# A change to a kernel

A Trainium2 kernel in Tile. Each change is traced through the code before it is run; then its result is given, and at the end why.

## The inputs

From the reference program:

~~~python
D_MODEL = 1024
BATCH = 1
SEQ = 1024
DEPTH = 2
GRID_W = 64
N_MIXERS = 2
NA_HEADS = 16
NA_HEAD_DIM = D_MODEL // NA_HEADS
NA_KH = 8
NA_KW = 16
DA_HEADS = 8
DA_HEAD_DIM = D_MODEL // (2 * DA_HEADS)
Q_BLOCK = 128
T5_BUCKETS = 32
T5_MAX_DIST = 128
D_FF = 2816
CONV_WIDTH = 3
PLE_DIM = 256
N_NORMS = 5
N_A_LAYERS = (DEPTH + 1) // 2
N_B_LAYERS = DEPTH // 2
EPS = 1e-6
kernel_name = "hybrid_natten_diffattn_convglu_encoder"
_drawn_inputs = setup_inputs
def setup_inputs(seed: int = 0) -> dict:
    key = jax.random.key(seed)
    ks = jax.random.split(key, 20)
    f32 = jnp.float32
    D, F = D_MODEL, D_FF
    nrm = lambda k, s: jax.random.normal(k, s, f32)
    return {
        'x': nrm(ks[0], (BATCH, SEQ, D)),
        'p': nrm(ks[1], (DEPTH, BATCH, SEQ, PLE_DIM)),
        'norm_g': 1.0 + 0.05 * nrm(ks[2], (DEPTH, N_NORMS, D)),
        'na_w_qkv': nrm(ks[3], (N_A_LAYERS, D, 3 * D)) * D ** -0.5,
        'na_rpb': 0.1 * nrm(ks[4], (N_A_LAYERS, NA_HEADS, 2 * NA_KH - 1, 2 * NA_KW - 1)),
        'na_w_o': nrm(ks[5], (N_A_LAYERS, D, D)) * D ** -0.5,
        'da_w_qkv': nrm(ks[6], (N_B_LAYERS, D, 3 * D)) * D ** -0.5,
        'da_lambda': 0.1 * nrm(ks[7], (N_B_LAYERS, 4, DA_HEAD_DIM)),
        'da_subln_g': 1.0 + 0.05 * nrm(ks[8], (N_B_LAYERS, 2 * DA_HEAD_DIM)),
        'da_w_o': nrm(ks[9], (N_B_LAYERS, D, D)) * D ** -0.5,
        't5_table': 0.1 * nrm(ks[10], (T5_BUCKETS, DA_HEADS)),
        'ffn_w_in': nrm(ks[11], (DEPTH, D, 2 * F)) * D ** -0.5,
        'ffn_conv_w': nrm(ks[12], (DEPTH, CONV_WIDTH, F)) * CONV_WIDTH ** -0.5,
        'ffn_conv_b': 0.02 * nrm(ks[13], (DEPTH, F)),
        'ffn_w_out': nrm(ks[14], (DEPTH, F, D)) * F ** -0.5,
        'ple_w_gate': nrm(ks[15], (DEPTH, D, D)) * D ** -0.5,
        'ple_w_proj': nrm(ks[16], (DEPTH, PLE_DIM, D)) * PLE_DIM ** -0.5,
    }
def setup_inputs(seed=0):
    import zlib
    import numpy as np
    out = dict(_drawn_inputs(seed))
    spreads = {}
    factors = {'t5_table': 3.679, 'ffn_conv_b': 3.834}
    for name, (base, spread) in spreads.items():
        noise = np.random.default_rng([zlib.crc32(name.encode()), seed]).standard_normal(out[name].shape)
        drawn = base * np.exp(spread * noise) if base else spread * noise
        out[name] = __import__('jax').numpy.asarray(drawn.astype(out[name].dtype))
    for name, factor in factors.items():
        out[name] = (out[name] * factor).astype(out[name].dtype)
    return out
~~~

## The kernel

This version passes the check below. Parts that the changes do not touch are left out, as marked.

~~~python
import math
from contextlib import ExitStack
import concourse.bass as bass
import concourse.tile as tile
from concourse import mybir
from concourse._compat import with_exitstack
F32 = mybir.dt.float32
F32R = mybir.dt.float32r
AF = mybir.ActivationFunctionType
ALU = mybir.AluOpType
PSUM = bass.MemoryType.PSUM
DRAM = bass.MemoryType.DRAM
ENG = mybir.EngineType
P = 128
D = 1024
SEQ = 1024
NT = SEQ // P
KT = D // P
# ... lines 19 to 21 left out
KEYS = 3 * P
# ... lines 23 to 29 left out
RPITCH = 31
CW = 31 * RPITCH
RW = 1440
FW = 2 * SEQ - 1
TW = FW - P + 1
BIG = 1e30
class Begun:
    def __init__(self, trunk, layer, X):
        self.trunk, self.layer, self.X = trunk, layer, X
        self.A = [trunk.weights_of(layer, 0)]
        self.o = [{k: trunk.operand(self.A[0][k]) for k in ("A11", "A12")}, {}]
        self.begun = []
    def weight(self, f, k):
        self.o[f][k] = self.trunk.operand(self.A[f][k])
    def weights(self):
        k = self.trunk
        k.spare = k.page(k.r1, "r1", (P, 8, 512))
        self.S = k.spare[:, :4].rearrange("p (f s) (k n) -> p f s k n", f=2, k=4)
        self.A.append(k.weights_of(self.layer, 1, k.spare[:, 6:].rearrange("p a (k n) -> p (a k) n", k=4)))
        self.weight(1, "A11")
    def one(self, f):
        k = self.trunk
        ps = k.bank(k.pj)
        k.product(ps, self.o[f]["A11"], self.X["B11"], True)
        self.begun.append([self.A[f], self.S[:, f], ps, k.spare[:, 4 + f], None, None])
    def copy(self, f):
        ps, p1 = self.begun[f][2:4]
        self.trunk.nc.scalar.activation(p1, ps, AF.Copy)
    def two(self, f):
        self.trunk.product(self.begun[f][2], self.o[f]["A12"], self.X["B21"], False)
    def sum1(self, f):
        A, S = self.A[f], self.S[:, f]
        self.trunk.nc.vector.tensor_tensor(out=S[:, 0], in0=A["A21"], in1=A["A22"], op=ALU.add)
    def sum2(self, f):
        A, S = self.A[f], self.S[:, f]
        self.trunk.nc.vector.tensor_tensor(out=S[:, 1], in0=S[:, 0], in1=A["A11"], op=ALU.subtract)
    def high(self, f, s):
        k = self.trunk
        o = k.page(k.ws, "ws", (P, 2, 4, P), F32R)
        k.high(self.S[:, f, s], o[:, 0])
        self.begun[f][5 - s] = o
# ... lines 71 to 76 stand in the diff
        self.i, self.out, self.taps = ins, out, taps or {}
        pool = lambda name, bufs, **k: ctx.enter_context(tc.tile_pool(name=name, bufs=bufs, reuse_waits="tile", **k))
        self.const = pool("const", 1)
        self.small = pool("small", 4)
        self.raw = pool("raw", 3)
        self.ws = pool("ws", 4)
        self.r1 = pool("r1", 4)
        self.r2 = pool("r2", 4)
        self.pj = pool("pj", 2, space=PSUM)
        self.tr = pool("tr", 2, space=PSUM)
        self.dram = pool("dram", 1, space=DRAM)
        self.n = 0
    def uid(self, s):
        self.n += 1
        return f"{s}_{self.n}"
    def page(self, pool, tag, shape=(P, D), dt=F32, **k):
        return pool.tile(list(shape), dt, tag=tag, name=self.uid(tag), **k)
    def col(self, tag):
        return self.small.tile([P, 1], F32, tag=tag, name=self.uid(tag))
    def bank(self, pool=None):
        return (pool or self.tr).tile([P, 512], F32, tag="b1", name=self.uid("b1"))
    def scratch(self, name, shape):
        if name in self.taps:
            return self.taps[name]
        return self.dram.tile(list(shape), F32, tag=name, name=name)
    def high(self, src, hi):
        return self.nc.scalar.activation(hi, src, AF.Copy).ins
    def low(self, src, hi, lo):
        return self.nc.vector.tensor_tensor(out=lo, in0=src, in1=hi.bitcast(F32), op=ALU.subtract).ins
    def split(self, src, hi, lo, scale=None):
        nc = self.nc
        if scale is None:
            return self.high(src, hi), self.low(src, hi, lo)
        nc.scalar.activation(hi, src, AF.Copy, scale=scale)
        nc.vector.scalar_tensor_tensor(
            out=lo, in0=src, scalar=scale, in1=hi.bitcast(F32), op0=ALU.mult, op1=ALU.subtract
        )
    def behind(self, later, first):
        why = mybir.DependencyInfo(mybir.DependencyClass.NoSync, mybir.DependencyReason.DATA)
        for a in later:
            for b in first:
                if a.engine == b.engine:
                    self.tc.add_manual_dep(a, b.name, why, reason="order")
    def load_split(self, src, shape=(P, D), dst=None, scale=None):
        raw = self.page(self.raw, "raw", shape)
        self.asked = self.nc.sync.dma_start(raw, src).ins
# ... lines 123 to 126 left out
        self.did = self.split(raw, hi, lo, scale)
        return hi, lo
    def mm3(self, out, sta, mov, first, last, onto=False):
        mm = self.nc.tensor.matmul
        mm(out, sta[0], mov[0], start=first, stop=False, skip_group_check=onto)
        mm(out, sta[0], mov[1], start=False, stop=False, skip_group_check=onto)
        mm(out, sta[1], mov[0], start=False, stop=last, skip_group_check=onto)
    def rstd(self, src, junk, tag="ss"):
        ss = self.col(tag)
        self.squared = self.nc.scalar.activation(junk, src, AF.Square, scale=D**-0.5, accum_out=ss).ins
        self.nc.vector.tensor_single_scalar(out=ss, in_=ss, scalar=EPS, op=ALU.add)
# ... lines 138 to 147 left out
    def transposed(self, h, put, pool=None, groups=(0, 1)):
        for g in groups:
            put(g, self.turned(h, g, pool))
# ... lines 151 to 201 left out
    def put_hT(self, hT, t, unblock=False):
        def put(g, ps):
            hi, lo = hT[0][g], hT[1][g]
            if unblock:
                v = lambda a: a.rearrange("p k (r c i) -> p k r c i", r=ROWS, c=NB)[:, :, :, t, :]
                self.split(ps.rearrange("p k (r i) -> p k r i", r=ROWS), v(hi), v(lo))
            else:
                self.split(ps, hi[:, :, t * P : t * P + P], lo[:, :, t * P : t * P + P])
# ... lines 210 to 212 left out
    def proj(self, w, hT, dst, tb, a=0, b=512):
        for kt in range(KT):
            self.mm3(
                dst[:, a:b], (w[0][:, kt, :], w[1][:, kt, :]), self.hT_of(hT, kt, slice(tb * 512 + a, tb * 512 + b)),
                kt == 0, kt == KT - 1,
            )
            yield
    def project(self, w, hT, dst, tb, a=0, b=512):
        for _ in self.proj(w, hT, dst, tb, a, b):
            pass
    def wblock(self, src):
        return self.load_split(src, (P, KT, P))
    def first_weights(self, layer):
        W = self.i["qkv"][layer]
        return self.wblock(W[KT]), self.wblock(W[0])
    def head_pages(self):
        A, B = (self.page(self.r2, "r2", (P, 4, SEQ), F32R) for _ in range(2))
        return [A[:, 0], A[:, 1]], [A[:, 2], A[:, 3]], [B[:, 0], B[:, 1]], B
    own = [slice(0, 64), slice(64, 128)]
    def put_keys(self, ps, s, KH, KL, maps=(0, 1)):
# ... lines 233 to 249 left out
    def qkv_stream(self, layer, hT, x, first, mid):
        nc = self.nc
        W = self.i["qkv"][layer]
        if layer == 0:
            begun, wv = first
        else:
            wk, wq = first
        values = lambda: None
        for j in range(KT):
            if layer == 1:
                A = self.page(self.r2, "r2", (P, 4, SEQ), F32R)
            else:
                Q, KH, KL, B = self.head_pages() if j else begun
# ... lines 263 to 273 left out
            def queries(tb):
                s = slice(tb * 512, tb * 512 + 512)
                ps = self.bank(self.pj)
                for kt, _ in enumerate(self.proj(wq, hT, ps, tb)):
                    if j == 0 and tb == 0:
                        mid(kt)
                    yield
                if layer == 1:
                    self.split(ps, A[:, 0, s], A[:, 1, s], -0.125)
                else:
                    self.put_queries(ps, s, Q)
            if j or layer:
                yield from keys(0)
                if j == 0:
                    yield from queries(0)
                yield from keys(1)
                wv = self.wblock(W[2 * KT + j])
                if j > 0:
                    yield from queries(0)
                yield from queries(1)
            self.qk[j] = (Q, KH, KL) if layer == 0 else A
            if j == KT - 1:
                emb = self.embeddings(layer)
                next(emb)
            if j + 1 < KT:
                wk = self.wblock(W[KT + j + 1])
                if layer == j == 0:
                    self.behind(self.did, self.entered)
            if layer == 0:
                v = B[:, 2:4].rearrange("p a (t m w) -> p (a t) m w", t=4, m=2)
                def put(g, t):
                    o, t = v[:, 4 * g : 4 * g + 4], t.rearrange("p k (m w) -> p k m w", m=2)
                    self.split(t, o[:, :, :, 0:64], o[:, :, :, 64:128])
            else:
                v = self.page(x, "v", (P, KT, P))
                def put(g, t):
                    nc.scalar.activation(v[:, 4 * g : 4 * g + 4], t, AF.Copy)
            vT = self.page(self.raw, "raw")
            tables = self.da_tables() if j == layer == 0 else None
            for tb in range(2):
                ps = self.bank(self.pj)
                for kt, _ in enumerate(self.proj(wv, hT, ps, tb)):
                    if tables and tb == 0 and kt > 3:
                        next(tables)
                    if tb == 1 and kt == (4, 7)[layer]:
                        self.transposed(vT, put, groups=(0,))
                        self.v[2 * j] = v
                    yield
                nc.scalar.activation(vT[:, tb * 512 : tb * 512 + 512], ps, AF.Copy)
            if j + 1 < KT:
                wq = self.wblock(W[j + 1])
            if layer == 0:
                if j == 0:
                    self.lam()
                self.da_skew(j)
            def values(j=j, v=v, vT=vT, put=put):
                self.transposed(vT, put, groups=(1,))
                self.v[2 * j + 1] = v
        yield
        values()
        self.last_rows(layer)
        yield from emb
# ... lines 336 to 356 stand in the diff
        f = R.rearrange("q w -> (q w)")
        dst = bass.AP(f.tensor, f.offset + 8 * RPITCH, [[CI * RW + RPITCH, ROWS], [RW + 1, CI], [1, 465]])
        nc.sync.dma_start(dst, self.i["na_rpb"][h].partition_broadcast(P))
        S = self.page(x, "shift", (P, 16, RPITCH), bufs=1)
        o = 15 * RPITCH + 7
        nc.sync.dma_start(S.rearrange("p a b -> p (a b)")[:, 0 : CW - o], R[:, o:CW])
        B = self.page(x, "bias", (P, 896))
        for a, nb, k0 in ((0, 3, 0), (384, 2, 8), (640, 2, 0)):
            v = lambda w: w[:, a : a + nb * P].rearrange("p (b r i) -> p b r i", b=nb, r=ROWS)
            s = S[:, :, k0 : k0 + nb * CI].rearrange("p r (b i) -> p b r i", b=nb)
            nc.gpsimd.tensor_tensor(out=v(B), in0=v(self.mask), in1=s, op=ALU.subtract)
        return B
    def softmax_pre(self, s, bias, e):
        nc = self.nc
        mn = self.col("mn")
        nc.vector.tensor_tensor_reduce(
            out=e, in0=s, in1=bias, scale=1.0, scalar=3e38, op0=ALU.add, op1=ALU.min, accum_out=mn
# ... lines 374 to 377 left out
    def na_scores(self, x, n):
# ... lines 379 to 381 left out
        Q, KH, KL = self.qk[j]
        if g == 0:
            self.bias = self.na_bias(x, 2 * j + m)
        E = self.page(x, "E", (P, 2, KEYS))
        first = []
        for u in range(2):
# ... lines 388 to 390 left out
            first.append(k0)
            ba = 384 if c == 0 else 640 if c == NB - 1 else 0
            s = self.ps.tile([P, 512], F32, tag="s", name=self.uid("s"))
            q, ks = Q[m][:, c * P : c * P + P], slice(k0 * P, k1 * P)
            mm(s[:, :nk], q, KH[m][:, ks], start=True, stop=False)
            mm(s[:, :nk], q, KL[m][:, ks], start=False, stop=True)
            e = E[:, u, :nk]
# ... lines 398 to 402 left out
        if g > 0:
            blocks.append((2 * g - 1, 0))
        if g < 3:
            blocks.append((2 * g + 2, 1))
        self.chunk[n] = E, first, blocks
    def na_turn(self, x, n, g):
        E, first, blocks = self.chunk[n]
        t = self.bank()
        part = blocks[4 * g : 4 * g + 4]
        for i, (kb, u) in enumerate(part):
            ka = (kb - first[u]) * P
            self.nc.tensor.transpose(t[:, i * P : i * P + P], E[:, u, ka : ka + P], self.ident)
        c = n % 4 * 2
        places = [3 * kb + c + u - kb + 1 for kb, u in part]
# ... lines 417 to 420 left out
    def na_values(self, x, n, oT):
# ... lines 422 to 434 left out
        for i, (kb, c, w) in enumerate(steps):
            out, at = o[:, c % 4 * P : (c % 4 + w) * P], 3 * kb + c - kb + 1
# ... lines 437 to 452 left out
    def na(self, hT, oT, first, mid):
        nc = self.nc
        N = 4 * N_HEADS
        with self.tc.tile_pool(name="xa0", bufs=2, reuse_waits="tile") as x, \
# ... lines 457 to 473 left out
            self.tick(3 / 6)
            for n in range(N + 2):
# ... lines 476 to 478 left out
                if n - 2 == N - 9:
                    self.jobs[:0] = self.after_values
                    self.after_values = []
                self.tick(0.3)
                if n + 1 < N:
                    self.need(self.qk, (n + 1) // 8)
                    self.na_scores(x, n + 1)
                self.tick(0.3)
                if n < N:
                    self.na_turn(x, n, 0)
                self.tick(0.2)
                if n < N:
                    self.na_turn(x, n, 1)
                self.tick(0.2)
            self.drain()
    def da_tables(self):
        nc = self.nc
        t = self.page(self.r2, "r2", (32, 2, 2048))
# ... lines 497 to 500 left out
        for c in range(4):
            s = slice(c * 512, min(c * 512 + 512, FW))
            ps = self.bank()[:D_HEADS, : s.stop - s.start]
            nc.tensor.matmul(ps, tab, hot[:, s], start=True, stop=True)
            nc.scalar.activation(f[:, s], ps, AF.Copy)
            if c < 3:
                yield
        self.t5 = self.dram.tile([D_HEADS, FW], F32, tag="t5f", name="t5f")
        nc.sync.dma_start(self.t5, f)
        self.skewed = []
        yield
    def da_skew(self, h):
        W = FW + P
        R = self.dram.tile([P, W], F32, tag=f"t5s{h}", name=f"t5s{h}")
        flat = R.rearrange("q w -> (q w)")
        dst = bass.AP(flat.tensor, flat.offset, [[W + 1, P], [1, FW]])
        copy = self.nc.sync.dma_start(dst, self.t5[h].partition_broadcast(P)).ins
        self.behind([copy], [self.asked])
        self.skewed.append(R)
    def da_scores(self, x, n):
        nc = self.nc
        h, t = n // NT, n % NT
        A = self.qk[h]
        if t == 0:
            self.T = self.page(x, "T", (P, TW))
            nc.sync.dma_start(self.T, self.skewed[h][:, P - 1 : P - 1 + TW])
        s = [self.ps.tile([P, 1024], F32, tag="s", name=self.uid("s")) for _ in range(2)]
        q = slice(t * P, t * P + P)
        for half in range(2):
            w = slice(half * 512, half * 512 + 512)
            for z, (a, b) in enumerate(((0, 2), (0, 3), (1, 2))):
                for m in range(2):
# ... lines 533 to 539 stand in the diff
        c = self.col("c")
        nc.vector.reciprocal(c, sm)
        nc.vector.scalar_tensor_tensor(out=c, in0=r0, scalar=c, in1=self.neglam, op0=ALU.mult, op1=ALU.mult)
        nc.vector.reciprocal(r0, r0)
        done = nc.vector.scalar_tensor_tensor(out=w, in0=e[1], scalar=c, in1=w, op0=ALU.mult, op1=ALU.add).ins
        self.job(self.exp, done)
    def da_turn(self, x, n, g):
        nc = self.nc
        w, r0 = self.chunk[n][:2]
        if g == 0:
            self.chunk[n] = w, r0, self.page(x, "wT", (P, KT, P))
        wT = self.chunk[n][2]
        t = self.bank()
        for k in range(4):
            c = (4 * g + k) * P
            nc.tensor.transpose(t[:, k * P : k * P + P], w[:, c : c + P], self.ident)
        t = t.rearrange("p (k t) -> p k t", k=4)
        if g == 0:
            self.turned_w = nc.scalar.activation(wT[:, 0:4], t, AF.Copy).ins
        else:
            self.job(self.turned_w, nc.vector.tensor_copy(wT[:, 4:8], t).ins)
    def da_values(self, x, n):
        nc = self.nc
        V = self.v[2 * (n // NT)]
        _, r0, wT = self.chunk[n]
        b = self.bank()
        o = b[:, :P]
        for k in range(KT):
            nc.tensor.matmul(o, wT[:, k], V[:, k], start=k == 0, stop=k == KT - 1)
# ... lines 569 to 571 left out
        nc.vector.tensor_scalar(out=r, in0=r, scalar1=1.0 / P, scalar2=EPS, op0=ALU.mult, op1=ALU.add)
# ... lines 573 to 575 left out
    def da_out(self, x, n, oT):
        nc = self.nc
        h, t = n // NT, n % NT
        b, os = self.chunk.pop(n)
        tr = b[:, P : 2 * P]
        nc.tensor.transpose(tr, os, self.ident)
        cols = slice(t * P, t * P + P)
        if h == D_HEADS - 1:
            if t == 0:
                self.opage = self.page(self.raw, "raw")
            nc.scalar.activation(self.opage[:, cols], tr, AF.Copy, scale=self.subg)
        else:
            ot = self.page(x, "ot", (P, P))
            nc.scalar.activation(ot, tr, AF.Copy, scale=self.subg)
            nc.sync.dma_start(oT[h][:, cols], ot)
    def da(self, hT, oT, first, mid):
        N = NT * D_HEADS
# ... lines 593 to 604 stand in the diff
                    self.need(self.v, (n - 1) // NT * 2 + 1)
                    self.da_values(x, n - 1)
                if n + 1 < N:
                    self.need(self.qk, (n + 1) // NT)
                    self.da_scores(x, n + 1)
                if n == N:
                    self.drain()
                if n < N:
                    self.da_turn(x, n, 0)
                self.tick(0.34)
                if n < N:
                    self.da_turn(x, n, 1)
                self.tick(0.16)
                if n > 0:
                    self.da_out(x, n - 1, oT)
                self.tick(0.5)
    def psum(self, name, bufs):
        return self.tc.tile_pool(name=self.uid("ps" + name), bufs=bufs, space=PSUM, reuse_waits="tile")
    def resident(self, pool, tag, src, scale):
        rows = []
        parts = [self.page(pool, tag, (P, 4, D), F32R) for _ in range(2)]
        for kt in range(KT):
            if kt == 2:
                yield
            if kt == 4:
                parts = [self.page(pool, tag, (P, 4, D), F32R) for _ in range(2)]
            raw = self.page(self.ws, "ws") if kt < 2 else self.page(self.raw, "raw")
            self.nc.sync.dma_start(raw, src[kt * P : kt * P + P])
            rows.append(tuple(a[:, kt % 4] for a in parts))
            self.split(raw, *rows[kt], scale[:, kt : kt + 1])
        yield rows
    def last_rows(self, layer):
        nc = self.nc
        src = self.i[("na_w_o", "da_w_o")[layer]]
        self.W, self.part0 = [], None
        page = lambda dt=F32R: self.page(self.r1, "r1", (P, 4, D), dt)
        pages = [page(), page(), page(F32)]
        raw = {}
        def load(kt):
            if kt < 4:
                raw[kt] = pages[2][:, kt]
            else:
                raw[kt] = self.page(self.raw, "raw")
            nc.sync.dma_start(raw[kt], src[kt * P : kt * P + P])
        def row(kt):
            if kt == 4:
                del pages[2]
                pages.extend([page(), page()])
            hi, lo = pages[2 * (kt // 4) : 2 * (kt // 4) + 2]
            parts = hi[:, kt % 4], lo[:, kt % 4]
            did = self.split(raw.pop(kt), *parts)
            self.W.append(parts)
            if kt == 4:
                raw["part"] = self.part_raw(layer, 0)
            if kt == 5:
                load(6)
            return did
        def part():
            self.part0 = self.part_of(raw.pop("part"))
            load(7)
            return self.did
        for kt in range(6):
            load(kt)
        self.jobs += [lambda kt=kt: row(kt) for kt in range(6)] + [part, None] + [lambda kt=kt: row(kt) for kt in (6, 7)]
        if layer == 1:
            def second():
                self.part1 = self.out_part(layer, SECOND)
                return self.did
            self.part1 = None
            self.jobs += [None, second]
    def job(self, act, dve):
        if self.jobs:
            todo = self.jobs.pop(0)
            if todo:
                self.behind(todo(), (act, dve))
    def hurry(self):
        todo = self.jobs.pop(0)
        if todo:
            todo()
    def row(self, kt):
        while len(self.W) <= kt:
            self.hurry()
        return self.W[kt]
    def times(self, out, sta, mov, first=True):
        for _ in self.times_steps(out, sta, mov, first):
            pass
    def times_steps(self, out, sta, mov, first=True, last=True):
        mm = self.nc.tensor.matmul
        n = len(sta)
        for k, ((sh, sl), (wh, wl)) in enumerate(zip(sta, mov)):
            for z, (a, b) in enumerate(((sh, wh), (sh, wl), (sl, wh))):
                for half in range(len(out)):
                    w = slice(half * 512, half * 512 + 512)
                    mm(out[half], a, b[:, w], start=first and k + z == 0, stop=last and k == n - 1 and z == 2)
                if z == 0:
                    yield
            yield
    def part_raw(self, layer, t):
        raw = self.page(self.raw, "raw", (P, KT - 1, P))
        self.nc.sync.dma_start(raw, self.oT[layer][: KT - 1, :, t * P : t * P + P].rearrange("j p t -> p j t"))
        return raw
    def part_of(self, raw):
        hi, lo = self.page(self.ws, "ws", (P, KT, P), F32R), self.page(self.ws, "ws", (P, KT, P), F32R)
        self.did = self.split(raw, hi[:, : KT - 1], lo[:, : KT - 1])
# ... lines 709 to 711 left out
    def first_out(self):
        while self.part0 is None:
            self.hurry()
        hi, lo = self.part0
        m = [self.bank(self.pj), self.bank(self.pj)]
        yield
        yield from self.times_steps(
            m, [(hi[:, k], lo[:, k]) for k in range(KT - 1)], (self.row(k) for k in range(KT - 1)), last=False
        )
        self.row(KT - 1)
        self.out0 = hi, lo, m
    def second_out(self):
        while self.part1 is None:
            self.hurry()
        hi, lo = self.part1
        m = self.ps.tile([P, D], F32, tag="s", name=self.uid("m"))
        m = [m[:, :512], m[:, 512:]]
        yield from self.times_steps(m, [(hi[:, k], lo[:, k]) for k in range(KT - 1)], self.W, last=False)
        self.out1 = hi, lo, m
    def mix_out(self, layer, x_in, x1):
        nc = self.nc
        sub = ALU.subtract
        X = {k: self.page(self.r2, "r2", (P, 2, 4, 512), F32R) for k in ("B11", "T2", "B21", "T1")}
        self.xl = self.tc.tile_pool(name=f"xl{layer}", bufs=1, reuse_waits="tile", side="right")
        xl = self.xl.__enter__()
        with ExitStack() as pools:
            x = pools.enter_context(self.tc.tile_pool(name=f"xb{layer}", bufs=2, reuse_waits="tile"))
# ... lines 739 to 742 left out
            W, last = self.W, self.opage
# ... lines 744 to 749 left out
            def load(t, xi=None, part=None):
                hi, lo = part or self.out_part(layer, t)
                self.split(last[:, t * P : t * P + P], hi[:, KT - 1], lo[:, KT - 1])
                return hi, lo, xi or load_x(t)
            with self.tc.manual_schedule(engines={ENG.SP}):
                second = self.out_part(layer, order[1]) if layer == 0 else self.out1[:2]
# ... lines 756 to 760 left out
            def of(a, t):
                if layer == 0:
                    return a.rearrange("p k (r c i) -> p k r c i", r=ROWS, c=NB // 2)[:, :, :, t % 4, :]
                return a[:, :, t % 4 * P : t % 4 * P + P]
# ... lines 765 to 767 left out
            tt = nc.vector.tensor_tensor
            def grid(a):
                return a.rearrange("p k (r i) -> p k r i", r=ROWS) if layer == 0 else a
            def sums(h):
                return [grid(h[:, w : w + 512].rearrange("p (k t) -> p k t", k=4)) for w in (0, 512)]
# ... lines 773 to 781 left out
            def put(t, h):
                t1, t2 = sums(h)
                def of_group(g, ps):
                    if t < 4:
                        self.split(grid(ps), *both(("B11", "B21")[g], t))
                        if g == 1:
                            self.high(grid(ps), of(b21, t))
                    elif g == 0:
                        sum_t1(t, ps, t1)
                        self.high(grid(ps), of(b12, t))
                        self.split(t1, *both("T1", t))
                    else:
                        self.high(grid(ps), of(b22, t))
                        sum_t2(t, t1, t2)
                        self.split(t2, *both("T2", t))
                        sum_t3(t), sum_t4(t, t2)
                return of_group
            def product_of(n, t, amid=None):
                hi, lo, xi = ready.pop(0)
                part = [(hi[:, k], lo[:, k]) for k in range(KT)]
# ... lines 802 to 903 left out
    def weights_of(self, layer, f, second=None):
        raw = []
# ... lines 906 to 910 left out
    def operand(self, src, pool=None):
        o = self.page(self.ws, "ws", (P, 2, 4, P), F32R) if pool is None else self.page(pool, "wa", (P, 2, 4, P), F32R, bufs=4)
        self.did = self.split(src, o[:, 0], o[:, 1])
        return o
# ... lines 915 to 919 left out
    def gated(self, layer, X, spill, spare):
        nc = self.nc
        sub, add = ALU.subtract, ALU.add
        cw = lambda k, f: self.convw[:, layer, k, f : f + 1]
        S, Z = self.spare[:, :4].rearrange("p s (k n) -> p s k n", k=4), self.spare[:, 4:]
# ... lines 925 to 951 left out
        with self.tc.tile_pool(name=f"xd{layer}", bufs=1, reuse_waits="tile") as y, self.psum("c", 2) as pc:
            tt, act, pool = nc.vector.tensor_tensor, nc.scalar.activation, nc.gpsimd.tensor_tensor
# ... lines 954 to 958 left out
            class Block:
                def __init__(b, f, begun=None):
                    b.f, b.begun = f, begun is not None
                    if b.begun:
                        b.A, b.T, b.pa, b.p1, s2, s1 = begun
                        b.o = {"S2": s2, "S1": s1}
                    else:
                        b.A, b.T, b.o = self.weights_of(layer, f), S, {}
                    b.v, b.c = vs[f % 2], cvs[f % 3]
                def at(b, s):
                    n = int(s[1]) - 1
                    return b.T[:, n % 2 if b.begun else n]
                def sum(b, s, tt=tt):
# ... lines 972 to 974 left out
                    of = lambda k: b.A[k] if k in b.A else b.at(k)
                    tt(out=b.at(s), in0=of(x), in1=of(y), op=op)
                def part(b, *keys):
                    for k in keys:
                        own = b.begun or k not in ("A11", "A12", "S3")
                        b.o[k] = self.operand(b.A[k] if k in b.A else b.at(k), y if own else None)
# ... lines 981 to 1090 left out
            for f in range(FT):
# ... lines 1092 to 1116 left out
                p, c, t1, t2 = f // 2, b.c, slice(0, 512), slice(512, 1024)
# ... lines 1118 to 1127 left out
    def mixed(self, layer, f_acc, spill, spare, ps):
        nc = self.nc
        sub, add = ALU.subtract, ALU.add
# ... lines 1131 to 1137 left out
        self.turns = 0
        def quadrant(n, q):
            c = min(2, NP - 2 * n)
            if (n, q) not in loaded:
                loaded.add((n, q))
                src = w[:, 2 * n : 2 * n + c, q // 2, q % 2 * 512 : q % 2 * 512 + 512]
# ... lines 1144 to 1147 left out
        def product(ps, key, mov, first, read=()):
            for n in range((NP + 1) // 2):
                c = min(2, NP - 2 * n)
                raw = self.page(self.raw, "raw", (P, 2, 512))
                asked.append(nc.sync.dma_start(raw[:, :c], spill[key][2 * n : 2 * n + c].rearrange("n p t -> p n t")).ins)
                b = mov(n)
                for i in range(c):
                    at = self.turns % 4
# ... lines 1156 to 1176 left out
        c11, c12 = [f_acc[t][:, :512] for t in range(4)], [f_acc[t][:, 512:] for t in range(4)]
# ... lines 1178 to 1180 left out
        def sums(out, ps, b):
            return [nc.vector.tensor_tensor(out=out[t], in0=ps[t], in1=b[t], op=add).ins for t in range(4)]
# ... lines 1183 to 1200 left out
    def embed(self, layer, f_acc, x, x1, x3, product, ps):
        nc = self.nc
        last = layer == 1
        next(product)
        hT = None if last else self.hT_pages(self.r1, "r1")
# ... lines 1206 to 1208 left out
        h, part, e, opened = [None] * NT, [None] * NT, [None] * NT, []
# ... lines 1210 to 1220 left out
        def turn(t, pool=None):
            hi, lo = part[t] = [self.page(self.ws, "ws", (P, KT, P), F32R) for _ in range(2)]
            self.transposed(h[t], lambda g, ps: self.split(ps, hi[:, 4 * g : 4 * g + 4], lo[:, 4 * g : 4 * g + 4]), pool)
# ... lines 1224 to 1235 left out
        def to_next(t, groups=(0, 1)):
            self.transposed(e[t], self.put_hT(hT, t), self.pj if t < NT - 2 else None, groups)
        def mid(k):
# ... lines 1239 to 1243 left out
        for n, _ in enumerate(product):
# ... lines 1245 to 1249 left out
        W = next(gates)
# ... lines 1251 to 1274 left out
    def embeddings(self, layer):
        nc = self.nc
        a = self.page(self.r2, "r2", (P, 2, 2, SEQ), F32R)
        b = self.page(self.r2, "r2", (P, 2, 2, D), F32R)
        load = []
        for o, src in ((a, self.i["pT"]), (b, self.i["ple_w_proj"])):
            for k in range(2):
                load.append((src[layer][k * P : k * P + P], (o[:, k, 0], o[:, k, 1])))
        raws, done = [], []
        def begin(pool, tag):
            raws.append(self.page(pool, tag))
            nc.sync.dma_start(raws[-1], load[len(raws) - 1][0])
        def job(n):
            did = self.split(raws[n], *load[n][1])
            if len(raws) < len(load):
                begin(self.raw, "raw")
            done.append(n)
            return did
        for p, t in ((self.raw, "raw"), (self.ws, "ws"), (self.ws, "ws"))[: 3 if layer == 0 else 1]:
            begin(p, t)
        todo = [lambda n=n: job(n) for n in range(4)]
        self.jobs += todo[: 2 if layer == 0 else 4]
        self.after_values = [] if layer else todo[2:]
        yield
        assert not self.after_values
        while len(done) < len(load):
            self.hurry()
        for t in range(NT):
            s = slice(t * P, t * P + P)
            e = self.page(self.ws, "ws")
            for half in range(2):
                w = slice(half * 512, half * 512 + 512)
                o = self.bank(self.pj)
                for k in range(2):
                    self.mm3(o, (a[:, k, 0, s], a[:, k, 1, s]), (b[:, k, 0, w], b[:, k, 1, w]), k == 0, k == 1)
                    yield
                nc.scalar.activation(e[:, w], o, AF.Copy)
            nc.sync.dma_start(self.pp[layer][s], e)
    def enter(self, hT):
        hs = [self.page(self.r2, "r2", (P, 4, D)) for _ in range(2)]
        first = Q, KH, KL, _ = self.head_pages()
        W = self.i["qkv"][0]
        nc = self.nc
        with self.tc.tile_pool(name="xe", bufs=1, reuse_waits="tile") as x, \
             self.tc.manual_schedule(engines={ENG.SP, ENG.Activation, ENG.DVE}):
            def load(t):
                xs.append(self.page(x, "x", bufs=NT))
                self.nc.sync.dma_start(xs[t], self.rows_of(self.i["x"], t, True))
            def block(src):
                raw = self.page(self.raw, "raw", (P, KT, P))
# ... lines 1325 to 1341 left out
            def turn(t):
                self.transposed(hs[t // 4][:, t % 4], self.put_hT(hT, t))
# ... lines 1344 to 1355 left out
            def put(n):
                s = slice(n * 512, n * 512 + 512)
                return (lambda m: self.put_keys(banks[0], s, KH, KL, (m,))), (lambda: self.put_queries(banks[1], s, Q))
            xs, sums, banks = [], [], [None, None]
            row, ones, g0 = self.page(x, "row", (1, D)), self.page(x, "ones", (1, P)), self.page(x, "g0")
# ... lines 1361 to 1365 left out
            wk = block(W[KT])
            load(2), load(3)
            wq = block(W[0])
            for t in range(4, NT):
                load(t)
            wv = block(W[2 * KT])
# ... lines 1372 to 1376 left out
            wk = parts(wk)
# ... lines 1378 to 1381 left out
            wq = parts(wq)
# ... lines 1383 to 1408 left out
            wv = parts(wv)
# ... lines 1410 to 1413 left out
    def run(self):
# ... lines 1415 to 1421 left out
        hT = self.hT_pages(self.r1, "r1")
        self.constants()
        first, mid = self.enter(hT)
        self.late_constants()
        for n in range(2):
            if n == 1:
                first = self.first_weights(1)
            (self.na, self.da)[n](hT, self.oT[n], first, mid)
            X = self.mix_out(n, x_in[n], x1[n])
# ... lines 1431 to 1433 left out
            with self.tc.tile_pool(name=f"xc{n}", bufs=1, reuse_waits="tile") as x, \
                 self.tc.tile_pool(name=f"xe{n}", bufs=1, reuse_waits="tile") as y:
# ... lines 1436 to 1440 left out
                hT, mid = next(begun)
@with_exitstack
def trunk_kernel(ctx, tc, ins, out, taps=None):
    trunk = Trunk(ctx, tc, ins, out, taps)
    with tc.manual_schedule(engines={mybir.EngineType.PE}):
        trunk.run()
def lay_out(x, p, norm_g, na_w_qkv, na_rpb, na_w_o, da_w_qkv, da_lambda, da_subln_g, da_w_o, t5_table,
# ... lines 1448 to 1456 left out
    mid = row_ok & (kc >= ci) & (kc < ci + 16)
# ... lines 1458 to 1484 left out
def kernel(**inputs):
# ... lines 1486 to 1490 left out
    ins = {n[3:]: nc.dram_tensor(n, a.shape, mybir.dt.from_np(a.dtype), kind="ExternalInput").ap() for n, a in arrays.items()}
# ... lines 1492 to 1496 left out
~~~

## The check

Each version is built for the chip and then run in the instruction-level simulator with its race detector on. The run must end, and the outputs must be finite and agree with the reference within bounds. A version can fail by a data race, a semaphore race, a deadlock, NaN or inf, wrong values, a read of memory that it has not written, or a refusal by the build. The simulator fills memory that was never written with NaN and refuses most reads of bytes that still belong to an earlier tile. Tile gives a tile its slot at its first write; tiles of one tag take their slots in the order in which the code first writes them, while other ready work may be reordered; a deadlock over slots is found when the kernel is built.

## Change 1, to the kernel above

~~~diff
--- before.py
+++ after.py
@@ -71,6 +71,78 @@
         return o
     def low(self, f, s, o):
         self.trunk.low(self.S[:, f, s], o[:, 0], o[:, 1])
+PAIRS = [("kq", 1), ("kq", 2), ("v", 2), ("kq", 3), ("kq", 4), ("v", 4), ("kq", 5), ("kq", 6), ("v", 6), ("kq", 7)]
+PRODUCTS = (
+    ("A11", "B11", 0), ("S2", "T2", 1), ("A12", "B21", 0), ("S3", "T3", 1), ("S1", "T1", 2), ("A22", "T4", 1), ("S4", "B22", 2),
+)
+class Pair:
+    def __init__(self, trunk, W, room, kind, j):
+        self.trunk, self.room, self.kind, self.j = trunk, room, kind, j
+        self.src = (W[KT + j], W[j]) if kind == "kq" else (W[2 * KT + j], W[2 * KT + j + 1])
+        self.A, self.o, self.ps = {}, {}, {}
+    def load(self, n):
+        k = self.trunk
+        w = k.page(k.raw, "raw", (P, KT, P))
+        k.nc.sync.dma_start(w, self.src[n])
+        self.A[f"A{n + 1}1"], self.A[f"A{n + 1}2"] = w[:, :4], w[:, 4:]
+    def sums(self):
+        A, tt = self.A, self.trunk.nc.gpsimd.tensor_tensor
+        S = lambda n: self.room[:, n].rearrange("p (k n) -> p k n", k=4)
+        A["S1"], A["S2"], A["S3"], A["S4"] = (S(n) for n in range(4))
+        tt(out=A["S1"], in0=A["A21"], in1=A["A22"], op=ALU.add)
+        tt(out=A["S2"], in0=A["S1"], in1=A["A11"], op=ALU.subtract)
+        tt(out=A["S3"], in0=A["A11"], in1=A["A21"], op=ALU.subtract)
+        tt(out=A["S4"], in0=A["A12"], in1=A["S2"], op=ALU.subtract)
+    def operand(self, q):
+        k = PRODUCTS[q][0]
+        self.o[k] = self.trunk.operand(self.A[k])
+    def begin(self, x):
+        k = self.trunk
+        if self.kind == "kq":
+            self.h = k.page(k.r2, "r2", (P, 4, SEQ), F32R)
+        else:
+            self.h = [k.page(x, "v", (P, KT, P), bufs=3) for _ in range(2)]
+    def bank(self, n, q):
+        first = n not in self.ps
+        if first:
+            self.ps[n] = self.trunk.bank(self.trunk.pj)
+        return self.ps[n], first
+    def out(self, row, half, src, turns, turn, wait):
+        k, j = self.trunk, self.j
+        if self.kind == "v":
+            turns.append([wait, turn(self.h[row], half, src, 2 * (j + row) + half)])
+            return
+        s = slice(half * 512, half * 512 + 512)
+        if row:
+            k.split(src, self.h[:, 0, s], self.h[:, 1, s], -0.125)
+        else:
+            k.split(src, self.h[:, 2, s], self.h[:, 3, s])
+    def put(self, q, turns, turn):
+        nc, ps = self.trunk.nc, self.ps
+        tt, act = nc.vector.tensor_tensor, nc.scalar.activation
+        c11, p1, u, w, c5 = (self.room[:, n] for n in (1, 4, 5, 6, 7))
+        if q == 0:
+            act(p1, ps[0], AF.Copy)
+        elif q == 1:
+            tt(out=u, in0=ps[1], in1=p1, op=ALU.add)
+        elif q == 2:
+            if self.kind == "v":
+                act(c11, ps[0], AF.Copy)
+            self.out(0, 0, c11 if self.kind == "v" else ps[0], turns, turn, 3)
+        elif q == 3:
+            tt(out=w, in0=ps[1], in1=p1, op=ALU.add)
+        elif q == 4:
+            act(c5, ps[2], AF.Copy)
+            nc.gpsimd.tensor_tensor(out=w, in0=w, in1=c5, op=ALU.add)
+            self.out(1, 1, w, turns, turn, 4)
+        elif q == 5:
+            tt(out=p1, in0=ps[1], in1=p1, op=ALU.add)
+            self.out(1, 0, p1, turns, turn, 3)
+        else:
+            tt(out=u, in0=ps[2], in1=u, op=ALU.add)
+            self.out(0, 1, u, turns, turn, 3)
+            if self.kind == "kq":
+                self.trunk.qk[self.j] = self.h
 class Trunk:
     def __init__(self, ctx, tc, ins, out, taps=None):
         self.ctx, self.tc, self.nc = ctx, tc, tc.nc
@@ -336,21 +408,150 @@
         yield from self.first_out()
         if layer == 1:
             yield from self.second_out()
+    def da_stream(self, hT, x, first, mid):
+        nc = self.nc
+        W = self.i["qkv"][1]
+        wk, wq = first
+        turns = []
+        def step():
+            for t in turns:
+                t[0] -= 1
+            while turns and turns[0][0] < 0:
+                turns.pop(0)[1]()
+        def heads(j):
+            self.qk[j] = None
+            del self.qk[j]
+            return self.page(self.r2, "r2", (P, 4, SEQ), F32R)
+        A = heads(0)
+        def plain(w, tb, wait=None):
+            s = slice(tb * 512, tb * 512 + 512)
+            ps = self.bank(self.pj)
+            for kt, _ in enumerate(self.proj(w, hT, ps, tb)):
+                if wait:
+                    wait(kt)
+                step()
+                yield
+            return s, ps
+        s, ps = yield from plain(wk, 0)
+        self.split(ps, A[:, 2, s], A[:, 3, s])
+        s, ps = yield from plain(wq, 0, mid)
+        self.split(ps, A[:, 0, s], A[:, 1, s], -0.125)
+        s, ps = yield from plain(wk, 1)
+        self.split(ps, A[:, 2, s], A[:, 3, s])
+        wv = self.wblock(W[2 * KT])
+        s, ps = yield from plain(wq, 1)
+        self.split(ps, A[:, 0, s], A[:, 1, s], -0.125)
+        self.qk[0] = A
+        tt, pool = nc.vector.tensor_tensor, nc.gpsimd.tensor_tensor
+        sub, add = ALU.subtract, ALU.add
+        part = lambda k, t: tuple(h[k][:, :, t * 512 : t * 512 + 512] for h in hT)
+        B11, B12, B21, B22 = part(0, 0), part(0, 1), part(1, 0), part(1, 1)
+        ring = self.page(self.r2, "r2", (P, 4, 2, 512), F32R)
+        raw = ring.bitcast(F32)
+        room = self.page(self.r2, "r2", (P, 8, 512))
+        stash = {n: self.dram.tile([4, P, 2, 512], F32, tag=f"stash{n}", name=f"stash{n}") for n in ("T2", "T3", "T4")}
+        f = lambda a: a.bitcast(F32)
+        def sums(k):
+            b = [tuple(f(a)[:, k] for a in x) for x in (B11, B12, B21, B22)]
+            t1, t2, t3, t4 = room[:, k], room[:, 4 + 3 * (k % 2)], room[:, 5], room[:, 6]
+            pool(out=t1, in0=b[1][0], in1=b[0][0], op=sub)
+            pool(out=t1, in0=t1, in1=b[1][1], op=add)
+            pool(out=t1, in0=t1, in1=b[0][1], op=sub)
+            tt(out=t2, in0=b[3][0], in1=t1, op=sub)
+            tt(out=t2, in0=t2, in1=b[3][1], op=add)
+            pool(out=t3, in0=t2, in1=b[0][0], op=sub)
+            pool(out=t3, in0=t3, in1=b[0][1], op=sub)
+            tt(out=t4, in0=b[2][0], in1=t2, op=sub)
+            tt(out=t4, in0=t4, in1=b[2][1], op=add)
+            for n, (key, t) in enumerate((("T2", t2), ("T3", t3), ("T4", t4))):
+                at = (3 * k + n) % 4
+                self.split(t, ring[:, at, 0], ring[:, at, 1])
+                nc.sync.dma_start(stash[key][k], raw[:, at])
+        def turn(v, g, src, way):
+            def of():
+                self.transposed(src, lambda _, t: nc.scalar.activation(v[:, 4 * g : 4 * g + 4], t, AF.Copy), groups=(0,))
+                self.v[way] = v
+            return of
+        tiles = []
+        for j in range(2):
+            v = self.page(x, "v", (P, KT, P), bufs=3)
+            vT = self.page(self.raw, "raw")
+            for tb in (0, 1) if j == 0 else (1, 0):
+                def also(kt):
+                    if kt % 4 == 1 and len(tiles) < 4:
+                        sums(len(tiles))
+                        tiles.append(kt)
+                s, ps = yield from plain(wv, tb, also)
+                nc.scalar.activation(vT[:, s], ps, AF.Copy)
+                turns.append([5, turn(v, tb, vT[:, s], 2 * j + tb)])
+                if j == tb == 1:
+                    for k in range(4):
+                        self.split(room[:, k], B12[0][:, k], B12[1][:, k])
+                    pairs = [Pair(self, W, room, *a) for a in PAIRS]
+                    pairs[0].load(0), pairs[0].load(1)
+                    pairs[0].sums()
+            if j == 0:
+                wv = self.wblock(W[2 * KT + 1])
+        moving = {"B11": B11, "B21": B21, "T1": B12, "B22": B22}
+        loads = [k for _ in pairs for k in ("T2", "T3", "T4")]
+        def load(k):
+            if todo[k] < len(loads):
+                nc.sync.dma_start(raw[:, k], stash[loads[todo[k]]][k])
+                todo[k] += 1
+        todo = [0] * 4
+        for k in range(4):
+            load(k)
+        emb = None
+        for n in range(3):
+            pairs[0].operand(n)
+        for i, p in enumerate(pairs):
+            last = i == len(pairs) - 1
+            after = None if last else pairs[i + 1]
+            p.begin(x)
+            for q, (a, b, bank) in enumerate(PRODUCTS):
+                if q + 3 < 7:
+                    p.operand(q + 3)
+                elif after:
+                    after.operand(q - 4)
+                if after and q in (1, 2):
+                    after.load(q - 1)
+                if after and q == 4:
+                    after.sums()
+                if last and q == 6:
+                    emb = self.embeddings(1)
+                    next(emb)
+                ps, first = p.bank(bank, q)
+                for k in range(4):
+                    mov = (ring[:, k, 0], ring[:, k, 1]) if b in stash else tuple(o[:, k] for o in moving[b])
+                    o = p.o[a]
+                    self.mm3(ps, (o[:, 0, k], o[:, 1, k]), mov, first and k == 0, k == 3, not first)
+                    if b in stash:
+                        load(k)
+                    step()
+                    yield
+                p.put(q, turns, turn)
+        yield
+        while turns:
+            turns.pop(0)[1]()
+        self.last_rows(1)
+        yield from emb
+        yield from self.first_out()
+        yield from self.second_out()
     def begin(self, stream):
-        self.stream, self.qk, self.v, self.credit = stream, {}, {}, 0.0
+        self.stream, self.qk, self.v, self.credit, self.rate = stream, {}, {}, 0.0, 6
         self.jobs = []
     def tick(self, part):
-        self.credit += part * 48 / 8
+        self.credit += part * self.rate
         while self.credit >= 1:
             self.credit -= 1
             if self.stream is not None:
                 self.stream = None if next(self.stream, self) is self else self.stream
     def need(self, made, j):
         while j not in made:
-            self.tick(8 / 48)
+            self.tick(1 / self.rate)
     def drain(self):
         while self.stream is not None:
-            self.tick(8 / 48)
+            self.tick(1 / self.rate)
     def na_bias(self, x, h):
         nc = self.nc
         R = self.skew[h % 2]
@@ -533,7 +734,7 @@
                     o = slice(64 * m, 64 * m + 64)
                     nc.tensor.matmul(s[m][:, w], A[o, a, q], A[o, b, w], start=z == 0, stop=z == 2)
         a = (NT - 1 - t) * P
-        e = [self.page(x, f"E{m}") for m in range(2)]
+        e = [self.page(x, f"E{m}", bufs=2 - m) for m in range(2)]
         r0, sm = [self.softmax_pre(s[m], self.T[:, a : a + SEQ], e[m]) for m in range(2)]
         w = e[0]
         self.chunk[n] = w, r0
@@ -593,12 +794,13 @@
         self.spool = self.psum("s", 2)
         self.ps = self.spool.__enter__()
         with self.tc.tile_pool(name="xa1", bufs=2, reuse_waits="tile") as x:
-            self.begin(self.qkv_stream(1, hT, x, first, mid))
+            self.begin(self.da_stream(hT, x, first, mid))
             self.chunk = {}
             self.need(self.qk, 0)
             self.da_scores(x, 0)
             self.tick(12 / 6)
             for n in range(N + 1):
+                self.rate = 6.5 if n < 2 * NT else 5.5
                 if n == N:
                     self.tick(0.6)
                 if n > 0:
~~~

### Trace

1. Hunks in diff order.
   - `Pair`, `PAIRS` and `PRODUCTS`: a seven-product scheme over two weight blocks. It uses raw pages, `ws` operands, `room` rows 0-7, `pj` banks and `v` pages with bufs=3.
   - `da_stream`: replaces `qkv_stream` for layer 1. `ring` and `room` are `r2` pages, the stash tiles are in DRAM, and B12 is overwritten with T1.
   - `begin`/`tick`/`need`/`drain`: the pace becomes `self.rate`.
   - `da_scores`: E0 keeps 2 bufs, E1 gets 1.
   - `da`: calls the new stream, with rate 6.5 for n < 16 and 5.5 after.

2. Algebra. `sums` gives t1 = B12-B11, t2 = B22-t1, t3 = t2-B11 = B22-B12 and t4 = B21-t2. `put` forms:
   - C11 = P1+P2 in bank 0;
   - u = P1+S2T2;
   - w = P1+S2T2+S3T3, then +S1T1 = C22;
   - p1 = w's base + A22T4 = C21;
   - u + S1T1 + S4B22 = C12.
   
   These match the block product. `mm3` starts the group only at `first and k == 0`, so the second product of a bank adds on set bits. The Trainium skill's PSUM page says a matmul without `first_mm` accumulates there.

3. Does overwriting B12 destroy an operand still to be read? For j=1 the halves run `(1, 0)`, and the split of `room[:, k]` into B12 follows tb=1. The remaining plain product reads tokens 0-511 only. All four `sums` ran at kt=1 and 5 of the two j=0 products. Closed.

4. `pj` has two slots and a pair uses three banks. Bank 0 is last read in `put(2)`, before bank 2 opens at q=4. The next pair's bank 0 opens after `put(5)` has read bank 1, and its bank 1 after `put(6)`. No third bank is ever live.

5. `room` reuse. c11 (row 1) is written in `put(2)`. Its turn waits 3 and fires at q=3, k=3, and `after.sums()` rewrites rows 0-3 at q=4. p1 is turned at q=6, k=3, and u at k=3 of the next q=0, both before their rewrites at the next `put(0)` and `put(1)`. w is turned at q=6, k=0. S4 becomes an operand at q=3. GpSimd touches only SBUF here: S rows, t rows, and w with the SBUF copy c5.

6. Raw and `ws`. `load(1)` at q=2 takes the slot of the current w0, whose last read, operand A12, was traced already. Operands run three ahead, which makes four `ws` pages with the current one. For pair 0, `pairs[1].load(0)` can take w0's slot and `load(1)` that of vT of j=1, whose last turn is at q=1, k=1. That turn needs neither that load nor its pages.

7. Count of `next` calls on the stream, c:
   - 4 × 8 = 32 for K/Q of head 0;
   - 4 × 8 = 32 for V, to 64;
   - 10 pairs × 7 × 4 = 280, to 344;
   - the bare `yield`, 345;
   - `embeddings`, 8 × 2 × 2 = 32 yields, to 377;
   - `first_out`, 1 + 7 × 2 = 15, to 392.
   
   Call 393 enters `second_out`.

8. Pace. `need(self.qk, 0)` ends at c=33, since `self.qk[0] = A` runs on the 33rd call. `tick(12 / 6)` at rate 6 gives 45. Each n adds 0.34+0.16+0.5 = 1 unit. For n = 0..15 that is 16 × 6.5 = 104, so c=149 when n=16 starts. From there c = 149 + 5.5(n-16).

9. `r2` slots against this pace. h2 (pair 1) is first written at c=105 and needs A0, whose last scores are traced at c=84. h3: 161 against 136. h4: 189 against 182. h5: 245 against 226. h6: 273 against 270. h7: 329 against 314. Each predecessor's last matmul stands earlier in PE order. `v` pages: v3 at 145 against 97, v4 at 220 against 149, v5 at 229 against 193, v6 at 304 against 237, v7 at 313 against 281. These hold.

10. Keys of `self.v`. For odd heads half 1 is registered before half 0, while `need` asks only for 2h+1. For head 1, v[2] comes at c=70 and is read near c=103. For head 3, the last turn is near c=148 and it is read near 198. No KeyError arises.

11. Where does `second_out` fall among the scores? It writes `m = self.ps.tile([P, D], F32, tag="s", ...)`. The pool is `self.psum("s", 2)`, which has two slots, and `da_scores` takes both with `s = [self.ps.tile([P, 1024], F32, tag="s", ...) for _ in range(2)]`. Iteration 60 starts at c = 149+5.5×44 = 391. After the 0.34 tick the credit stands at 392.87, and after the 0.16 tick at 393.75. So call 393 comes inside n=60, and m gets its first matmul there.

12. Scores still to come: iteration 61 traces `da_scores(x, 62)` and iteration 62 traces `da_scores(x, 63)`, the latter at c=402. A `need` that had to advance the stream would only raise c earlier, so it cannot postpone call 393.

13. Can m be released before n=62? `times_steps(..., last=False)` leaves its sum open over KT-1 = 7 rows, and it is kept in `self.out1`. The printed reader is `mix_out`, through `self.out1[:2]`, and it runs after `da` returns. The eighth row comes from `self.opage`, the last head's output. The loop up to n=64 reads `out1` nowhere.

14. Scores of n=62 therefore find one slot. The inner `for m in range(2)` writes s[0] in the free slot and then s[1], both needed before either group ends at z=2. s[1] waits for m's release, which needs PE matmuls traced later. `tc.manual_schedule(engines={...PE})` fixes the PE order, so the later matmuls cannot pass the blocked one. That is a cycle over slots.

15. Cross-check with the version before: 384 calls for eight heads at 48 each, so `second_out` starts at about call 433. At 6 per n, the last scores are traced at c=423. There m came after every score. The new stream is 40 calls shorter while the loop supplies only 16 fewer, which moves m ahead of two scores.

16. The rest, briefly. `embeddings(1)` pages take `ring` (free after q=5) and `room` (free after `put(6)` at c=345). E1 losing one buffer offsets the third `v`, 4 KiB each way. Nothing there fails earlier.

17. Weighing: the algebra and slot reuse of the pair scheme hold. The one fault is m holding one of two "s" slots while n=62 needs both, and it follows from fixed counts on every schedule. The forecast is a slot deadlock, expected to be found when the kernel is built.

Verdict before the run: it deadlocks (chance of passing: 10 in 100).

### Result

The version deadlocked.

~~~text
DeadlockException: Deadlock detected!
Tile r1_2883_17811 (needed by I-17814, InstDMACopy from kernel.py::1110) is waiting for a slot of tag 'r1' of pool 'r1' (bufs=4); all of that tag's slots are held by r1_2566_16166, r1_2567_16167, r1_2615_16375, r1_2616_16376.
Tile raw_2827_17344 (needed by I-17345, InstDMACopy from kernel.py::906) is waiting for a slot of tag 'raw' of pool 'raw' (bufs=3); all of that tag's slots are held by raw_2707_16748, raw_2809_17223, raw_2816_17254.
Tile ws_2810_17225 (needed by I-17227, InstActivation from kernel.py::175) is waiting for a slot of tag 'ws' of pool 'ws' (bufs=4); all of that tag's slots are held by ws_2640_16471, ws_2641_16472, ws_2700_16720, ws_2701_16721.
Tile s_2743_16927 (needed by I-16929, InstMatmult from kernel.py::735) is waiting for a slot of tag 's' of pool 'pss_1547' (bufs=2); all of that tag's slots are held by m_2738_16904, s_2742_16926.
If the tiles on a line above must be live at the same time, raise bufs= for their tag or give some of them another tag.
  line 1695, in kernel: with tile.TileContext(nc, schedule_with_timeline_sim=True) as tc:
~~~

## Trying a fix

Steps 11 to 14 found this: the last complete line shows `s_2743_16927` at line 735 waiting while `m_2738_16904` and `s_2742_16926` hold both slots of `pss_1547`. A repair can order `second_out` after the last `da_scores`; a gate does so without depending on call counts or rates.

~~~diff
--- before.py
+++ after.py
@@ -537,4 +537,6 @@
         yield from emb
         yield from self.first_out()
+        while NT * D_HEADS - 1 not in self.chunk:
+            yield
         yield from self.second_out()
     def begin(self, stream):
~~~

`da_scores` enters key 63 in `self.chunk` only after its scores are traced, and `da_out` removes it after the drain, so the gate opens and m follows every score. All `qk` and `v` entries exist by then, so no `need` can spin. The order before `second_out` stays as built. The risk is a second fault hidden behind the deadlock: a race, wrong values in the pair scheme, or a slot in `mix_out`. That is moderate. Chance of passing: 82 in 100.

The patched version passed the check.

The run confirms that `second_out` may follow the last `da_scores`; the patched version was not run on a chip. The patch cures the fault. It gives up filling roughly the calls from 393 to 405 with output products. Lowering `else 5.5` below about 5.2 would mend the order by count alone. In the cause, "the last complete line" is false: it is the last of the four `Tile` lines, with two whole lines after it.

## Why change 1 failed

The rule is that a tile held past the loop may not be first written while the loop still needs every slot of its tag. It comes from the two slots of tag `s` and the fixed PE order.

Count of stream calls: 45 after `tick(12 / 6)` and 51.5 at n=1. There `need(self.v, 1)` runs on to call 54, since the turn that sets `v[1]` is queued in call 49 with a wait of 5. That leaves 54.5, so n=16 starts at 152 and n=60 at 152+44×5.5=394. Call 393 falls in the last tick of n=59, ahead of `da_scores(x, 61)`. The `r1`, `raw` and `ws` lines are likely work queued behind.

Before the change, only the pace kept the order: 48 calls per head put the last scores near call 417 (45+62×6, plus any call that `need` forces) and `second_out` near 433.

On a chip. The build stops while the instructions are being ordered, so no program exists and nothing reaches a chip.

The trace in hindsight. The forecast was right, by the right cause; steps 11 to 14 decided it, though some of their positions slip. Step 8 is false: "so c=149 when n=16 starts" misses the three calls made by `need(self.v, 1)` at n=1; it is 152. The loop positions from n=1 on in steps 9, 10 and 12 are low by three for the same cause, so step 12's "at c=402" is 405. Hence step 11's "call 393 comes inside n=60" is false: it comes in n=59. Step 12's "Scores still to come" leaves out `da_scores(x, 61)`, traced in iteration 60. Step 14's "Scores of n=62 therefore find one slot" should be n=61, and step 17's "while n=62 needs both" has the same slip. Step 15's "ahead of two scores" is three, and its "the last scores are traced at c=423" is 421. Step 9's "273 against 270" becomes 273 against about 273, so "Each predecessor's last matmul stands earlier" fails or is marginal for h6. This is only a stall, since the next new bank (bank 2, at q=4) comes at call 277, after those scores. The message lists no `r2` tile, and the patched version, which leaves that order alone, passed.

To carry over. When a change shortens a generator or alters its pace beside a loop, recount the call at which it first takes a long-held slot of a shared tag, including calls forced by `need`. It must come after the loop's last use of all that tag's slots. A gate on the loop's own progress enforces this where a rate only happens to meet it.
